# A change to a kernel

A Trainium2 kernel in raw Bass. Each change is traced through the code before it is run; then its result is given, and at the end why.

## The inputs

From the reference program:

~~~python
D_MODEL = 1024
BATCH = 1
SEQ = 1024
DEPTH = 1
GRID_W = 64
CTX_LEN = 256
HEAD_DIM = 64
DIFF_HEADS = 4
DIFF_V_DIM = 2 * HEAD_DIM
GQA_HEADS = 8
GQA_KV_HEADS = 2
MIX_WIDTH = DIFF_HEADS * DIFF_V_DIM + GQA_HEADS * HEAD_DIM
IN_SIZES = (DIFF_HEADS * 2 * HEAD_DIM, DIFF_HEADS * 2 * HEAD_DIM, DIFF_HEADS * DIFF_V_DIM,
            GQA_HEADS * HEAD_DIM, GQA_KV_HEADS * HEAD_DIM, GQA_KV_HEADS * HEAD_DIM)
IN_WIDTH = sum(IN_SIZES)
ROPE_THETA = 10000.0
Q_BLOCK = 128
N_EXPERTS = 64
N_GROUPS = 8
TOPK_GROUPS = 4
TOP_K = 8
EXPERT_DIM = 256
SHARED_DIM = 256
ROUTED_SCALE = 2.5
EXPERT_BLOCK = 256
N_MOD = 6
EPS = 1e-6
kernel_name = "hybrid_diffattn_gqa_moe_dit_block"
_drawn_inputs = setup_inputs
def setup_inputs(seed: int = 0) -> dict:
    key = jax.random.key(seed)
    ks = jax.random.split(key, 32)
    f32 = jnp.float32
    def nrm(k, shape, scale):
        return jax.random.normal(k, shape, f32) * scale
    def gain(k, shape):
        return 1.0 + 0.1 * jax.random.normal(k, shape, f32)
    L, D = DEPTH, D_MODEL
    return {
        "x": nrm(ks[0], (BATCH, SEQ, D), 1.0),
        "c": nrm(ks[1], (BATCH, D), 1.0),
        "ctx": nrm(ks[2], (BATCH, CTX_LEN, D), 1.0),
        "c_ctx": nrm(ks[3], (D,), 1.0),
        "w_mod": nrm(ks[4], (L, D, N_MOD * D), D ** -0.5),
        "b_mod": nrm(ks[5], (L, N_MOD * D), 0.02),
        "g_pre_mix": gain(ks[6], (L, D)),
        "g_post_mix": gain(ks[7], (L, D)),
        "w_in": nrm(ks[8], (L, D, IN_WIDTH), D ** -0.5),
        "q_norm_g": gain(ks[9], (L, HEAD_DIM)),
        "k_norm_g": gain(ks[10], (L, HEAD_DIM)),
        "lambda_q1": nrm(ks[11], (L, HEAD_DIM), 0.1),
        "lambda_k1": nrm(ks[12], (L, HEAD_DIM), 0.1),
        "lambda_q2": nrm(ks[13], (L, HEAD_DIM), 0.1),
        "lambda_k2": nrm(ks[14], (L, HEAD_DIM), 0.1),
        "subln_g": gain(ks[15], (L, DIFF_V_DIM)),
        "w_out": nrm(ks[16], (L, MIX_WIDTH, D), MIX_WIDTH ** -0.5),
        "g_pre_ffn": gain(ks[17], (L, D)),
        "g_post_ffn": gain(ks[18], (L, D)),
        "w_router": nrm(ks[19], (L, D, N_EXPERTS), D ** -0.5),
        "router_bias": nrm(ks[20], (L, N_EXPERTS), 0.01),
        "w_exp_gate": nrm(ks[21], (L, N_EXPERTS, D, EXPERT_DIM), D ** -0.5),
        "w_exp_up": nrm(ks[22], (L, N_EXPERTS, D, EXPERT_DIM), D ** -0.5),
        "w_exp_down": nrm(ks[23], (L, N_EXPERTS, EXPERT_DIM, D), EXPERT_DIM ** -0.5),
        "w_sh_gate": nrm(ks[24], (L, D, SHARED_DIM), D ** -0.5),
        "w_sh_up": nrm(ks[25], (L, D, SHARED_DIM), D ** -0.5),
        "w_sh_down": nrm(ks[26], (L, SHARED_DIM, D), SHARED_DIM ** -0.5),
    }
def setup_inputs(seed=0):
    import zlib
    import numpy as np
    out = dict(_drawn_inputs(seed))
    spreads = {}
    factors = {}
    for name, (base, spread) in spreads.items():
        noise = np.random.default_rng([zlib.crc32(name.encode()), seed]).standard_normal(out[name].shape)
        drawn = base * np.exp(spread * noise) if base else spread * noise
        out[name] = __import__('jax').numpy.asarray(drawn.astype(out[name].dtype))
    for name, factor in factors.items():
        out[name] = (out[name] * factor).astype(out[name].dtype)
    return out
~~~

## The kernel

This version passes the check below. Parts that the changes do not touch are left out, as marked.

~~~python
import math
from contextlib import ExitStack
import numpy as np
import concourse.bass as bass
from concourse import mybir
F32 = mybir.dt.float32
F32R = mybir.dt.float32r
BF16 = mybir.dt.bfloat16
I32 = mybir.dt.int32
U32 = mybir.dt.uint32
ALU = mybir.AluOpType
ACT = mybir.ActivationFunctionType
AX = mybir.AxisListType
P = 128
D = 1024
KD = D // P
SEQ, CTX = 1024, 256
NT, NC = SEQ // P, CTX // P
KT_N = NT + NC
KEYS = SEQ + CTX
HD = 64
DH, GH, GKV = 4, 8, 2
NP = 8
NH = 2 * NP
QKW = 1664
NHEADS = QKW // HD
VW = 640
INW = 2304
E, FE = 64, 256
NG, TOPG, TOPK = 8, 4, 8
GRID_W = 64
ROUTED_SCALE = 2.5
LAM_INIT = 0.8 - 0.6 * math.exp(-0.3 * 0)
EPS = 1e-6
BIG = 1e30
DIFF_V = 2 * HD
# ... lines 37 to 43 stand in the diff
class Build:
    def __init__(self, nc):
        self.nc = nc
    def sb(self, st, name, shape, dt=F32):
        return st.enter_context(self.nc.sbuf_tensor(name, shape, dt))
    def pb(self, st, name, shape, dt=F32):
        return st.enter_context(self.nc.psum_tensor(name, shape, dt))
    def sem(self, st, name):
        return st.enter_context(self.nc.semaphore(name))
def chain(eng, s, start=0):
    n = [0]
    def step(ins):
        n[0] += 1
        ins.then_inc(s, 1)
        eng.wait_ge(s, start + n[0])
    step.n = n
    return step
A2, B2, G1, G2 = range(4)
def front(b, a, ident, rows, nlam, mhalf, vv, q_d, k_d):
    nc = b.nc
    MC = 512
    EARLY, NM = 4, 6 * D // MC
    RAW, WR = 4, 10
    PRE = WR - KD
    QK = KD // 4
    CH = [(512, 512, "k", 0), (2048, 256, "kv", 8), (1024, 512, "v", 0), (1536, 512, "q", 8), (0, 512, "q", 0)]
    ORDER = list(range(NC, KT_N)) + list(range(NC))
    units = [(c, t) for c in range(len(CH)) for t in ORDER if t >= NC or CH[c][2] != "q"]
    NU = len(units)
    heads = {"k": 8, "kv": 2, "v": 0, "q": 8}
    turned = [n for n in range(NU) if heads[CH[units[n][0]][2]]]
    normed = [n for n in range(NU) if CH[units[n][0]][3] == 8]
    last_of = [max(n for n in range(NU) if units[n][0] == c) for c in range(len(CH))]
    first_of = [min(n for n in range(NU) if units[n][0] == c) for c in range(len(CH))]
    LAG = 2
    GROUPS = [(range(2, 6), 256), (range(6, 10), 768), (range(0, 2), 0)]
    XSLOT = {t: s for s, t in enumerate((2, 3, 4, 5, 6, 7))}
    XSLOT.update({8: 0, 9: 1, 0: 2, 1: 3})
    XORDER = (2, 3, 4, 5, 6, 7, 8, 9, 0, 1)
    def stored(u, j):
        return sum(32 if CH[units[turned[i]][0]][2] == "q" else 64 for i in range(u, j, 2))
    def group_of(t):
        return next(g for g in range(3) if t in GROUPS[g][0])
    def h_turns_in(n, k):
        if n == 0:
            return [(0, k + 2)] if k + 2 < KD else []
        if n in (2, 3) and k % 2 == 1:
            return [(1, (n - 2) * 4 + k // 2)]
        if 4 <= n < 8 and k in (2, 5):
            return [(2, (n - 4) * 2 + k // 4)]
        return []
    turns = [("h", 0, 0), ("h", 0, 1)]
    for n in range(NU + LAG):
        if n < NU:
            for k in range(KD):
                turns += [("h", g, j) for g, j in h_turns_in(n, k)]
        if n - LAG in turned:
            turns.append(("qk", n - LAG))
    turn_no = {what: i for i, what in enumerate(turns)}
    MODS = {8 + i: i for i in range(4 * (NM - EARLY))}
    SPREADS = {8 + 4 * i + 5: i for i in range(NM - EARLY)}
    LATER = [(G1, 0), (G1, 1), (B2, 0), (B2, 1), (A2, 0), (A2, 1), (G2, 0), (G2, 1)]
    with ExitStack() as ph:
        with ExitStack() as early:
            wm = b.sb(early, "w_mod_first", [P, EARLY, KD, MC])
        hH = b.sb(ph, "hT_high", [P, KD, KEYS], F32R)
        hL = b.sb(ph, "hT_low", [P, KD, KEYS], F32R)
        raw = b.sb(ph, "w_in_raw", [P, RAW, 512])
        wH = b.sb(ph, "w_in_high", [P, WR, 512], F32R)
        wL = b.sb(ph, "w_in_low", [P, WR, 512], F32R)
        wl = b.sb(ph, "w_mod_later", [P, 2, QK, MC])
        xs = vv[:].rearrange("p t n -> p (t n)")
        qk = b.sb(ph, "qk_rows", [P, 2, 512])
        t1 = b.sb(ph, "rope_a", [P, 2, 512])
        t2 = b.sb(ph, "rope_b", [P, 512])
        rt = b.sb(ph, "rope_table", [P, NT, 2, HD])
        sH = b.sb(ph, "turned_high", [P, 2, 4, P], F32R)
        sL = b.sb(ph, "turned_low", [P, 2, 4, P], F32R)
        ht = b.sb(ph, "h_exact", [P, 512])
        cp = b.sb(ph, "mod_part", [P, MC])
# ... lines 124 to 187 left out
        def _(pool):
# ... lines 189 to 192 left out
            def rstd(dst, src, w, done):
                nc.gpsimd.tensor_tensor(dst, src, mhalf[:, 16:16 + w], ALU.add).then_inc(s_pool, 1)
# ... lines 195 to 204 left out
            for r, g in ((G1, "g_post_mix"), (A2, "g_pre_ffn"), (G2, "g_post_ffn")):
                pool.dma_start(rows[:, r], a[g].broadcast_to([P, D])).then_inc(s_gains, 16)
# ... lines 207 to 212 left out
        def _(sp):
# ... lines 214 to 218 left out
            def load_w(c, k):
                m = c * KD + k
                src, w, _, _ = CH[c]
                if m >= RAW:
                    sp.wait_ge(s_wl, m - RAW + 1)
                sp.dma_start(raw[:, m % RAW, 0:w], a["w_in"][0, k * P:(k + 1) * P, src:src + w]).then_inc(s_raw[m % RAW], 16)
# ... lines 225 to 283 left out
        def _(act):
# ... lines 285 to 300 left out
            def w_high(c, k):
# ... lines 302 to 309 left out
                act.activation(wH[:, m % WR, 0:w], raw[:, m % RAW, 0:w], ACT.Copy).then_inc(s_wh, 1)
# ... lines 311 to 319 left out
            def turned_high(n):
# ... lines 321 to 326 left out
                act.activation(sH[:, j % 2, 0:pairs], psT[:, i % 2, 0:pairs * P].rearrange("p (j n) -> p j n", n=P), ACT.Copy,
                               scale=SCALE if kind == "q" else 1.0).then_inc(s_Th, 1)
            def out_chunk(n):
# ... lines 330 to 334 left out
                if kind == "v":
                    act.wait_ge(s_T, turn_no["h", 2, KD - 1] + 1)
                    act.activation(vv[:, t, 0:512], psC[:, n % 4], ACT.Copy).then_inc(s_che, 1)
# ... lines 338 to 341 left out
                if kind == "kv":
                    act.wait_ge(s_T, turn_no["h", 2, KD - 1] + 1)
                    act.activation(vv[:, t, 512:640], psC[:, n % 4, w:w + P], ACT.Copy)
                act.activation(qk[:, n % 2, 0:w], psC[:, n % 4, 0:w], ACT.Copy).then_inc(s_che, 1)
# ... lines 346 to 358 left out
            for n in range(NU + LAG):
# ... lines 360 to 378 left out
                if n in SPREADS and LATER[SPREADS[n]][0] == B2:
# ... lines 380 to 382 left out
                    act.activation(rows[:, r, half * MC:(half + 1) * MC], psB[:], ACT.Copy).then_inc(s_row, 1)
# ... lines 384 to 389 left out
        def _(dve):
# ... lines 391 to 405 left out
            step(nc.vector.tensor_tensor(lamt[:, 4:5], lamt[:, 3:4], lamt[:, 2:3], ALU.subtract))
# ... lines 407 to 423 left out
            def w_low(c, k):
                m, w = c * KD + k, CH[c][1]
                dve.wait_ge(s_wh, m + 1)
                nc.vector.tensor_tensor(wL[:, m % WR, 0:w], raw[:, m % RAW, 0:w], wH[:, m % WR, 0:w].bitcast(F32), ALU.subtract).then_inc(s_wl, 1)
            def h_low(g, k):
# ... lines 429 to 437 left out
                nc.vector.tensor_tensor(hL[:, k, at:at + w], ht[:, 0:w], hH[:, k, at:at + w].bitcast(F32), ALU.subtract).then_inc(s_Tl, 1)
            def turned_low(n):
# ... lines 440 to 443 left out
                nc.vector.scalar_tensor_tensor(sL[:, j % 2, 0:pairs], psT[:, i % 2, 0:pairs * P].rearrange("p (j n) -> p j n", n=P),
                                               SCALE if kind == "q" else 1.0, sH[:, j % 2, 0:pairs].bitcast(F32),
                                               ALU.mult, ALU.subtract).then_inc(s_Tl, 1)
# ... lines 447 to 495 left out
            for k in range(RAW):
                w_low(0, k)
# ... lines 498 to 501 left out
            for n in range(NU + LAG):
                if n < NU:
                    c, t = units[n]
                    if n == last_of[c] and c + 1 < len(CH):
                        for k in range(PRE, KD):
                            w_low(c + 1, k)
                    if n == first_of[c] + 4 and c + 1 < len(CH):
                        for k in range(PRE):
                            w_low(c + 1, k)
                    for k in range(KD):
                        if n == 0 and k % 2 == 0 and k // 2 + RAW < KD:
                            w_low(0, k // 2 + RAW)
# ... lines 514 to 526 left out
                if n in SPREADS and LATER[SPREADS[n]][0] != B2:
                    j = SPREADS[n]
                    r, half = LATER[j]
                    R = rows[:, r, half * MC:(half + 1) * MC]
# ... lines 531 to 537 left out
        def _(pe):
# ... lines 539 to 574 left out
            for n in range(NU + LAG):
                if n < NU:
# ... lines 577 to 581 left out
                    for k in range(KD):
# ... lines 583 to 587 left out
                        for i, (H, W) in enumerate(((hH, wH), (hL, wH), (hH, wL))):
# ... lines 589 to 612 left out
def attention(b, a, ident, rows, nlam, mhalf, moe, wa, vv, q_d, k_d, o_d, rows_d, slot_d):
    nc = b.nc
    mask, total, before, ones, first_row, token = moe
# ... lines 616 to 657 left out
    with ExitStack() as ph:
# ... lines 659 to 702 left out
        S = psS[:].rearrange("p b n -> p (b n)")
# ... lines 704 to 706 left out
        def _(sp):
# ... lines 708 to 716 left out
            sp.dma_start(rows_d, rows[0:1].rearrange("p r n -> p (r n)")).then_inc(s_later, 16)
# ... lines 718 to 781 left out
        def _(act):
# ... lines 783 to 801 left out
            def out_p(u, kt):
# ... lines 803 to 806 left out
                act.activation(pd[:, g % KEEP], pT(u, kt), ACT.Copy).then_inc(s_ev, 1)
            def out_o(u):
# ... lines 809 to 811 left out
                act.activation(oT[:], psO[:], ACT.Copy).then_inc(s_oT, 1)
# ... lines 813 to 827 left out
        def _(dve):
# ... lines 829 to 848 left out
            def finish(u):
# ... lines 850 to 860 left out
                else:
# ... lines 862 to 865 left out
                    dve.sem_inc(s_o, 1)
# ... lines 867 to 982 left out
def output_and_router(b, a, ident, rows, mhalf, moe, wa, p8, s_slots, o_d, x1_d, h2_d, y_d, slot_d):
    nc = b.nc
    mask, total, before, ones, first_row, token = moe
    NA = wa.shape[1]
    with ExitStack() as ph:
        wb = b.sb(ph, "w_out_rest", [P, KD - NA, D])
        wL = b.sb(ph, "w_out_low", [P, KD, D], F32R)
        wH = b.sb(ph, "w_out_high", [P, KD, D], F32R)
# ... lines 991 to 1001 left out
        yb = b.sb(ph, "y_shared", [P, D])
# ... lines 1003 to 1013 left out
        psY = b.pb(ph, "ps_y", [P, 2, 512])
        psD = b.pb(ph, "ps_d", [P, 2, 512])
        psR = b.pb(ph, "ps_r", [P, 512])
        psG = b.pb(ph, "ps_g", [P, 512])
        S = {n: b.sem(ph, "r_" + n) for n in (
            "weights", "rest", "wH", "wL", "T", "Te", "oL", "proj", "sqP", "rs1", "x1", "sqX", "rs2", "h2", "logit", "expR", "gu",
            "expG", "act", "down", "yout", "routed", "rows", "dve", "pool")}
# ... lines 1021 to 1043 left out
        def _(sp):
# ... lines 1045 to 1058 left out
            for t in range(NT + 2):
# ... lines 1060 to 1072 left out
                if t >= 2:
                    sp.wait_ge(S["yout"], (t - 1) * 2)
                    sp.dma_start(y_d[(t - 2) * P:(t - 1) * P, :], yb[:]).then_inc(s_ys, 16)
# ... lines 1076 to 1079 left out
        def _(pool):
# ... lines 1081 to 1094 left out
            for t in range(NT + 2):
# ... lines 1096 to 1098 left out
                if 2 <= t <= NT:
                    pool.wait_ge(S["rows"], t - 1)
                    place(pool, slot_d, p8, token, s_slots, t - 2)
        @block.scalar
        def _(act):
            def high(i):
# ... lines 1105 to 1107 left out
                act.activation(wH[:, k:k + 2, h * 512:(h + 1) * 512], raw_of(h, k), ACT.Copy).then_inc(S["wH"], 1)
            def out_T(what, dst, w=4):
                n = turn_no[what]
                act.wait_ge(S["T"], n + 1)
                act.activation(dst, psT[:, n % 2, 0:w * P].rearrange("p (k n) -> p k n", n=P), ACT.Copy).then_inc(S["Te"], 1)
# ... lines 1113 to 1117 left out
            def squares(t, h):
                act.wait_ge(S["proj"], 2 * t + h + 1)
                act.activation(junk[:, h * 512:(h + 1) * 512], psY[:, h], ACT.Square, scale=D ** -0.5,
# ... lines 1121 to 1126 left out
            def exps(t):
                act.wait_ge(S["gu"], t + 1)
                act.activation(ga[:], psG[:, 0:FE], ACT.Exp, scale=-1.0).then_inc(S["expG"], 1)
                act.wait_ge(S["logit"], t + 1)
                act.activation(sc[:], psR[:, 0:E], ACT.Exp, scale=-1.0).then_inc(S["expR"], 1)
            def y_out(t):
                for h in range(2):
# ... lines 1134 to 1136 left out
                    act.activation(yb[:, h * 512:(h + 1) * 512], psD[:, h], ACT.Copy).then_inc(S["yout"], 1)
# ... lines 1138 to 1142 left out
            for t in range(NT + 2):
# ... lines 1144 to 1147 left out
                if 1 <= t <= NT:
                    for g in range(2):
                        if t >= 2:
                            act.wait_ge(S["gu"], t - 1)
# ... lines 1152 to 1163 left out
        def _(dve):
            step = chain(dve, S["dve"])
            def low(i):
                h, k = CHUNKS[i]
                dve.wait_ge(S["wH"], i + 1)
                nc.vector.tensor_tensor(wL[:, k:k + 2, h * 512:(h + 1) * 512], raw_of(h, k),
                                        wH[:, k:k + 2, h * 512:(h + 1) * 512].bitcast(F32), ALU.subtract).then_inc(S["wL"], 1)
            def low_o(t):
                for g in range(2):
                    dve.wait_ge(S["Te"], copy_no["o", t, g] + 1)
                    nc.vector.tensor_tensor(oL[:, 4 * g:4 * g + 4], psT[:, turn_no["o", t, g] % 2].rearrange("p (k n) -> p k n", n=P),
                                            oH[:, 4 * g:4 * g + 4].bitcast(F32), ALU.subtract).then_inc(S["oL"], 1)
            def residual(t):
# ... lines 1177 to 1183 left out
                step(nc.vector.scalar_tensor_tensor(x1[:], psY[:].rearrange("p b n -> p (b n)"), m[:, 4:5], rows[:, G1], ALU.mult, ALU.mult))
                nc.vector.tensor_tensor(x1[:], x1[:], xr[:], ALU.add).then_inc(S["x1"], 1)
            def modulated(t):
# ... lines 1187 to 1194 left out
                step(nc.vector.scalar_tensor_tensor(H, by_row(x1[:]), m[:, 7:8], by_row(rows[:, A2]), ALU.mult, ALU.mult))
                nc.vector.tensor_tensor(H, H, by_row(rows[:, B2]), ALU.add).then_inc(S["h2"], 1)
            def shared_act(t):
# ... lines 1198 to 1200 left out
                step(nc.vector.tensor_tensor(gb[:], gb[:], psG[:, 0:FE], ALU.mult))
                nc.vector.tensor_tensor(ga[:], gb[:], psG[:, FE:2 * FE], ALU.mult).then_inc(S["act"], 1)
# ... lines 1203 to 1234 left out
            def slots(t):
# ... lines 1236 to 1242 left out
                nc.vector.tensor_copy(p8[:, t % 2], r8[:, 5]).then_inc(S["rows"], 1)
# ... lines 1244 to 1264 left out
        def _(pe):
            def free(n):
# ... lines 1267 to 1269 left out
                if kind == "r":
                    pe.wait_ge(S["rows"], t + 1)
# ... lines 1272 to 1275 left out
            def t8(kind, t, src):
                for g in range(2):
                    n = turn_no[kind, t, g]
                    free(n)
                    for k in range(4):
                        c = (4 * g + k) * P
                        last = nc.tensor.transpose(psT[:, n % 2, k * P:(k + 1) * P], src[:, c:c + P], ident[:])
# ... lines 1283 to 1289 left out
            def proj(t, h):
# ... lines 1291 to 1293 left out
                for k in range(KD):
                    if t == 0 and k % 2 == 0:
                        pe.wait_ge(S["wL"], CHUNKS.index((h, k)) + 1)
                    cols = slice(h * 512, (h + 1) * 512)
                    for j, (A, W) in enumerate(((oH, wH[:, k, cols]), (oH, wL[:, k, cols]), (oL, wH[:, k, cols]))):
                        last = nc.tensor.matmul(psY[:, h], A[:, k], W, start=(k + j == 0), stop=(k == KD - 1 and j == 2))
# ... lines 1300 to 1309 left out
            def gate_up(t):
                if t >= 1:
                    pe.wait_ge(S["act"], t)
                for k in range(KD):
                    last = nc.tensor.matmul(psG[:], hT[:, k], w_g[:, k], start=(k == 0), stop=(k == KD - 1))
                last.then_inc(S["gu"], 1)
# ... lines 1316 to 1354 left out
def load_expert(eng, a, wgu, wdn, s_w, n):
    u, s = n % WS, s_w[n % WS]
    eng.dma_start(wgu[:, u, :, 0:FE], a["w_exp_gate"][0, n].rearrange("(p k) n -> p k n", k=KD)).then_inc(s, 16)
    eng.dma_start(wgu[:, u, :, FE:], a["w_exp_up"][0, n].rearrange("(p k) n -> p k n", k=KD)).then_inc(s, 16)
    eng.dma_start(wdn[:, u], a["w_exp_down"][0, n].rearrange("(k p) n -> p k n", p=P)).then_inc(s, 16)
def routing_tables(b, a, ident, mask, total, tab, wgu, wdn, s_w, p8, token, s_slots, slot_d):
    nc = b.nc
    NM = (E - 1) // WS
    G = TABLE // P
    with ExitStack() as ph:
        part = b.sb(ph, "block_numbers", [P, G])
        step_row = b.sb(ph, "ring_steps", [P, NM])
        w = b.sb(ph, "table_work", [P, 4, E])
        one = b.sb(ph, "ones_row", [P, E])
        ones = b.sb(ph, "ones_bf", [P, P], BF16)
        ci = b.sb(ph, "count_int", [P, E], I32)
        wide = b.sb(ph, "block_work", [P, 2, G, E])
        col = b.sb(ph, "columns", [P, 8, G])
        cl = b.sb(ph, "block_columns", [P, 3, G])
        pc = b.pb(ph, "ps_count", [P, 512])
        pt = b.pb(ph, "ps_table", [P, 3, 512])
        s_cst = b.sem(ph, "t_const")
        s_col = b.sem(ph, "t_cols")
        s_pe = b.sem(ph, "t_counts_then_rows")
        s_dve = b.sem(ph, "t_dve")
        block = ph.enter_context(nc.Block())
        @block.sync
        def _(sp):
            sp.dma_start(part[:], a["k_part"]).then_inc(s_cst, 16)
            sp.dma_start(step_row[:], a["k_steps"].broadcast_to([P, NM])).then_inc(s_cst, 16)
            for n in range(PRE):
                load_expert(sp, a, wgu, wdn, s_w, n)
            sp.wait_ge(s_cst, 32)
        @block.gpsimd
        def _(pool):
            place(pool, slot_d, p8, token, s_slots, NT - 1)
        @block.tensor
        def _(pe):
            pe.wait_ge(s_dve, 1)
            nc.tensor.matmul(pc[:, 0:E], ones[:], total[:, (NT - 1) % 2], start=True, stop=False)
            nc.tensor.matmul(pc[:, 0:E], ones[:], mask[:], start=False, stop=True).then_inc(s_pe, 1)
            pe.wait_ge(s_col, 1)
            for c in range(3):
                for g in range(G):
                    last = nc.tensor.matmul(pt[0:1, c, g * P:(g + 1) * P], cl[:, c, g:g + 1], ident[:], start=True, stop=True)
            last.then_inc(s_pe, 1)
        @block.vector
        def _(dve):
            step = chain(dve, s_dve)
            nc.vector.memset(one[:], 1.0)
            step(nc.vector.memset(ones[:], 1.0))
            dve.wait_ge(s_pe, 1)
            cf, nb, cum, done = (w[:, j] for j in range(4))
            step(nc.vector.tensor_scalar_add(cf, pc[:, 0:E], P - 1.0))
            step(nc.vector.tensor_copy(ci[:], cf))
            step(nc.vector.tensor_single_scalar(ci[:], ci[:], 7, ALU.arith_shift_right))
            step(nc.vector.tensor_copy(nb, ci[:]))
            step(nc.vector.tensor_tensor_scan(cum, one[:], nb, 0.0, ALU.mult, ALU.add))
            last, sc, st, k, r0 = (col[:, j] for j in range(5))
            ex, base, sl = (cl[:, j] for j in range(3))
            wide_of = lambda row: row.unsqueeze(1).broadcast_to([P, G, E])
            cmp, t0 = wide[:, 0], wide[:, 1]
            dve.wait_ge(s_cst, 32)
            step(nc.vector.tensor_scalar_add(last[:, 0:1], cum[:, E - 1:E], -1.0))
            step(nc.vector.tensor_scalar(sc, part[:], last[:, 0:1], None, ALU.min))
            step(nc.vector.tensor_tensor(cmp, wide_of(cum), sc.unsqueeze(2).broadcast_to([P, G, E]), ALU.is_le))
            step(nc.vector.tensor_tensor(t0, cmp, wide_of(nb), ALU.mult))
            step(nc.vector.reduce_sum(ex, cmp, AX.X))
            step(nc.vector.reduce_sum(st, t0, AX.X))
            step(nc.vector.tensor_tensor(st, part[:], st, ALU.subtract))
            step(nc.vector.tensor_scalar(r0, st, float(P), float(SEQ), ALU.mult, ALU.min))
            step(nc.vector.tensor_scalar_add(r0, r0, 1.0))
            step(nc.vector.scalar_tensor_tensor(base, ex, float(SEQ), r0, ALU.mult, ALU.add))
            step(nc.vector.tensor_tensor(cmp[:, :, 0:NM], step_row[:].unsqueeze(1).broadcast_to([P, G, NM]),
                                         ex.unsqueeze(2).broadcast_to([P, G, NM]), ALU.is_le))
            step(nc.vector.reduce_sum(k, cmp[:, :, 0:NM], AX.X))
            nc.vector.scalar_tensor_tensor(sl, k, -float(WS), ex, ALU.mult, ALU.add).then_inc(s_col, 1)
            step(nc.vector.tensor_copy(tab[0:1, 3, 0:E], cum[0:1]))
            step(nc.vector.tensor_scalar_add(tab[0:1, 3, E:E + 1], tab[0:1, 3, E - 1:E], 1))
            step(nc.vector.tensor_single_scalar(tab[0:1, 3, E:E + 1], tab[0:1, 3, E:E + 1], 1, ALU.arith_shift_right))
            dve.wait_ge(s_pe, 2)
            for c in range(3):
                step(nc.vector.tensor_copy(tab[0:1, c], pt[0:1, c, 0:TABLE]))
def experts(b, a, ident, tab, wgu, wdn, s_w, s_slots, h2_d, y_d, slot_d):
    nc = b.nc
    NS = SPLIT // 2
    RING = 8
    with ExitStack() as ph:
# ... lines 1443 to 1449 stand in the diff
        dl = b.sb(ph, "w_down_low", [P, 2, D], F32R)
        ga = b.sb(ph, "e_gate_a", [P, FE])
        gb = b.sb(ph, "e_gate_b", [P, FE])
        aH = b.sb(ph, "e_actT_high", [P, 2, P], F32R)
        aL = b.sb(ph, "e_actT_low", [P, 2, P], F32R)
        yb = [b.sb(ph, f"e_y{u}", [P, D]) for u in range(2)]
        wt = [b.sb(ph, f"e_weight{u}", [P, 1]) for u in range(2)]
        ir = b.sb(ph, "e_index_ring", [P, RING], U32)
        zero = b.sb(ph, "e_zero", [P, D])
        gi = [b.sb(ph, f"e_gather_index{u}", [P, 1], U32) for u in range(2)]
        si = [b.sb(ph, f"e_target_index{u}", [P, 1], U32) for u in range(2)]
        psX = b.pb(ph, "ps_x", [P, 2, 512])
        psG = b.pb(ph, "ps_gu", [P, 512])
        psA = b.pb(ph, "ps_a", [P, 512])
# ... lines 1464 to 1470 stand in the diff
        def read(eng, c, at, hi):
            return eng.value_load(tab[0:1, c, ds(at, 1)], min_val=0, max_val=hi)
        def blocks(eng, body):
            turns = eng.value_load(tab[0:1, 3, E:E + 1], min_val=1, max_val=NBLK // 2)
            with eng.Fori(0, turns) as i:
                for u in range(2):
                    body(i, i * 2 + u, u)
            return turns
        @block.sync
        def _(sp):
            def landed(n):
                sp.wait_ge(s_w[n % WS], (n // WS + 1) * 48)
                sp.sem_inc(S["landed"], 1)
            landed(0)
            sp.wait_ge(s_gather[1], 16)
            for n in range(PRE, WS):
                load_expert(sp, a, wgu, wdn, s_w, n)
                landed(n - 1)
            for n in range(WS, E):
                done = read(sp, 3, n - WS, NBLK)
                sp.wait_ge(S["dn"], done * 2 + 1)
                load_expert(sp, a, wgu, wdn, s_w, n)
                landed(n - 1)
            landed(E - 1)
        @block.gpsimd
        def _(pool):
            def index(n, u):
                row = read(pool, 1, n, E * SEQ)
                pool.sem_inc(S["carry"], 1)
                pool.dma_start(ir[:, ds(n & (RING - 1), 1)], slot_d[ds(row, P), :]).then_inc(s_index[u], 16)
            def gather(n, turn, u, first=False):
                pool.wait_ge(s_index[u], turn * 16 + 16)
                if not first:
                    pool.wait_ge(S["xT"], n * 2 - 2)
                    pool.wait_ge(S["weight"], n - 1)
                pool.sem_inc(S["carry"], 1)
                nc.gpsimd.tensor_copy(gi[u][:], ir[:, ds(n & (RING - 1), 1)]).then_inc(S["rows"], 1)
                pool.wait_ge(S["rows"], n + 1)
# ... lines 1509 to 1522 stand in the diff
            for u in range(2):
                pool.wait_ge(s_slots[u], NT // 2 * TOPK * 16)
            index(0, 0)
            index(1, 1)
            for what in (xg[0], xg[1], zero):
                nc.gpsimd.memset(what[:], 0.0).then_inc(S["zeroed"], 1)
            pool.wait_ge(S["zeroed"], 3)
            gather(0, 0, 0, True)
            gather(1, 0, 1, True)
            for n in range(2, 6):
                if n >= 4:
                    pool.wait_ge(s_index[n % 2], n // 2 * 16)
                index(n, n % 2)
            for h in range(2):
# ... lines 1537 to 1542 stand in the diff
                pool.wait_ge(s_index[u], turns * 16 + 48)
            pool.wait_ge(S["scat"], turns * 32 + 32)
        @block.scalar
        def _(act):
            def ring(n):
                return read(act, 2, n, WS - 1)
# ... lines 1549 to 1556 stand in the diff
                for g in range(2):
                    k0, k1 = 4 * g, min(4 * g + 4, SPLIT)
                    act.wait_ge(S["xT"], n * 2 + (g + 1))
# ... lines 1560 to 1567 stand in the diff
                act.activation(gb[:], psG[:, 0:FE], ACT.Silu).then_inc(S["silu"], 1)
            def a_high(n):
                act.wait_ge(S["aTp"], n + 1)
                act.activation(aH[:], psA[:, 0:2 * P].rearrange("p (k n) -> p k n", n=P), ACT.Copy).then_inc(S["aH"], 1)
            def down_high(n, slot):
                act.wait_ge(S["dn"], n * 2 + 1)
                act.activation(dh[:], wdn[:, ds(slot, 1)].rearrange("p o k n -> p (o k) n"), ACT.Copy).then_inc(S["dh"], 1)
            def body(i, n, u):
                a_high(n)
                down_high(n, ring(n))
                w_high(n + 2, ring(n + 2))
# ... lines 1579 to 1588 stand in the diff
            w_high(1, ring(1))
            silu(0)
            x_high(1)
            blocks(act, body)
        @block.vector
        def _(dve):
            def ring(n):
                return read(dve, 2, n, WS - 1)
            def w_low(n, slot, js):
                for j in js:
                    dve.wait_ge(S["wH"], n * NS + (j + 1))
                    nc.vector.tensor_tensor(wL[:, 2 * j:2 * j + 2], wgu[:, ds(slot, 1), 2 * j:2 * j + 2].rearrange("p o k n -> p (o k) n"),
                                            wH[:, 2 * j:2 * j + 2].bitcast(F32), ALU.subtract).then_inc(S["wL"], 1)
            def x_low(n):
                for g in range(2):
                    k0, k1 = 4 * g, min(4 * g + 4, SPLIT)
                    dve.wait_ge(S["xH"], n * 2 + (g + 1))
                    if k1 > k0:
                        nc.vector.tensor_tensor(xL[:, k0:k1], psX[:, g, 0:(k1 - k0) * P].rearrange("p (k n) -> p k n", n=P),
                                                xH[:, k0:k1].bitcast(F32), ALU.subtract).then_inc(S["xL"], 1)
            def weight(n, turn, u):
                dve.wait_ge(s_gather[u], turn * 16 + 16)
                e = read(dve, 0, n, E - 1)
                nc.vector.tensor_scalar_add(wt[u][:], xg[u][:, ds(e + D, 1)], 0.0).then_inc(S["weight"], 1)
            def gate(n, u):
                dve.wait_ge(S["weight"], n + 1)
                dve.wait_ge(S["silu"], n + 1)
                nc.vector.scalar_tensor_tensor(ga[:], gb[:], wt[u][:, 0:1], psG[:, FE:2 * FE], ALU.mult, ALU.mult).then_inc(S["act"], 1)
            def a_low(n):
                dve.wait_ge(S["aH"], n + 1)
                nc.vector.tensor_tensor(aL[:], psA[:, 0:2 * P].rearrange("p (k n) -> p k n", n=P),
                                        aH[:].bitcast(F32), ALU.subtract)
            def down_low(n, slot):
                dve.wait_ge(S["dh"], n + 1)
                nc.vector.tensor_tensor(dl[:], wdn[:, ds(slot, 1)].rearrange("p o k n -> p (o k) n"),
                                        dh[:].bitcast(F32), ALU.subtract).then_inc(S["dl"], 1)
            def body(i, n, u):
                a_low(n)
                down_low(n, ring(n))
                slot = ring(n + 2)
                w_low(n + 2, slot, range(0, 1))
# ... lines 1630 to 1637 stand in the diff
            w_low(1, slot, range(0, 1))
# ... lines 1639 to 1645 stand in the diff
            def t_x(n, turn, u, head=False):
                pe.wait_ge(s_gather[u], turn * 16 + 16)
                for g in range(2):
                    if not head:
                        pe.wait_ge(S["xH"], n * 2 + (g - 1))
                        pe.wait_ge(S["xL"], n * 2 + (g - 1))
                    for k in range(4):
                        c = (4 * g + k) * P
                        last = nc.tensor.transpose(psX[:, g, k * P:(k + 1) * P], xg[u][:, c:c + P], ident[:])
                    last.then_inc(S["xT"], 1)
            def gate_up(n):
                slot = read(pe, 2, n, WS - 1)
# ... lines 1658 to 1672 stand in the diff
                pe.wait_ge(S["y"], n * 2 + 2)
                for h in range(2):
                    for j, (A, W) in enumerate(((aH, dh), (aH, dl), (aL, dh))):
                        for k in range(2):
                            last = nc.tensor.matmul(psY[:, h], A[:, k], W[:, k, h * 512:(h + 1) * 512],
                                                    start=(j + k == 0), stop=(j + k == 3))
                    last.then_inc(S["dn"], 1)
            def t_a(n):
                pe.wait_ge(S["act"], n + 1)
                for k in range(2):
                    last = nc.tensor.transpose(psA[:, k * P:(k + 1) * P], ga[:, k * P:(k + 1) * P], ident[:])
                last.then_inc(S["aTp"], 1)
            def body(i, n, u):
                gate_up(n + 1)
                t_x(n + 2, i + 1, u)
                down(n)
                t_a(n + 1)
            pe.sem_inc(S["dn"], 1)
            t_x(0, 0, 0, True)
            gate_up(0)
            t_x(1, 0, 1)
            t_a(0)
            blocks(pe, body)
def final(b, a, rows_d, mhalf, x1_d, y_d, out):
    nc = b.nc
    with ExitStack() as ph:
        yt = b.sb(ph, "y_tiles", [P, NT, D])
        xt = b.sb(ph, "x1_tiles", [P, NT, D])
        g2 = b.sb(ph, "gain_row", [P, D])
        junk = b.sb(ph, "f_square", [P, 2, D], BF16)
        ms = b.sb(ph, "f_mean", [P, 3, NT])
        s_y = [b.sem(ph, f"y_loaded{h}") for h in range(NT // 2)]
        s_x = b.sem(ph, "x1_loaded")
        s_sq = b.sem(ph, "f_sq")
        s_rs = b.sem(ph, "f_rs")
        s_o = b.sem(ph, "f_out")
        s_dve = b.sem(ph, "f_dve")
        s_st = b.sem(ph, "f_stored")
        block = ph.enter_context(nc.Block())
        @block.sync
        def _(sp):
            for h in range(NT // 2):
                sp.dma_start(yt[:, 2 * h:2 * h + 2], y_d[2 * h * P:(2 * h + 2) * P, :].rearrange("(t p) n -> p t n", p=P)).then_inc(s_y[h], 16)
            for t in range(NT):
                sp.wait_ge(s_o, t + 1)
                sp.dma_start(out[0, t * P:(t + 1) * P, :], yt[:, t]).then_inc(s_st, 16)
            sp.wait_ge(s_st, NT * 16)
        @block.scalar
        def _(act):
            act.dma_start(g2[:], rows_d[:, G2 * D:(G2 + 1) * D].broadcast_to([P, D])).then_inc(s_x, 16)
            act.dma_start(xt[:], x1_d.rearrange("(t p) n -> p t n", p=P)).then_inc(s_x, 16)
            for t in range(NT):
                act.wait_ge(s_y[t // 2], 16)
                if t >= 2:
                    act.wait_ge(s_sq, t - 1)
                act.activation(junk[:, t % 2], yt[:, t], ACT.Square, scale=D ** -0.5, accum_out=ms[:, 0, t:t + 1]).then_inc(s_sq, 1)
        @block.gpsimd
        def _(pool):
            for t in range(NT):
                pool.wait_ge(s_sq, t + 1)
                nc.gpsimd.tensor_tensor(ms[:, 1, t:t + 1], ms[:, 0, t:t + 1], mhalf[:, 16:17], ALU.add).then_inc(s_rs, 1)
                pool.wait_ge(s_rs, 2 * t + 1)
                nc.gpsimd.tensor_tensor(ms[:, 2, t:t + 1], ms[:, 1, t:t + 1], mhalf[:, 0:1], ALU.pow).then_inc(s_rs, 1)
        @block.vector
        def _(dve):
            step = chain(dve, s_dve)
            dve.wait_ge(s_x, 32)
            for t in range(NT):
                dve.wait_ge(s_rs, 2 * t + 2)
                step(nc.vector.scalar_tensor_tensor(yt[:, t], yt[:, t], ms[:, 2, t:t + 1], g2[:], ALU.mult, ALU.mult))
                nc.vector.tensor_tensor(yt[:, t], yt[:, t], xt[:, t], ALU.add).then_inc(s_o, 1)
def ds(start, size):
    return bass.ds(start, size)
def program(nc, a, out):
    b = Build(nc)
    q_d = nc.dram_tensor("q_scratch", [2, 2 * NP, HD, SEQ], F32).ap()
    k_d = nc.dram_tensor("k_scratch", [10, 2, HD, KEYS], F32).ap()
    o_d = nc.dram_tensor("o_scratch", [SEQ, D], F32).ap()
    x1_d = nc.dram_tensor("x1_scratch", [SEQ, D], F32).ap()
    h2_d = nc.dram_tensor("h2_scratch", [SEQ, D + E], F32).ap()
# ... lines 1753 to 1755 left out
    with ExitStack() as top:
# ... lines 1757 to 1764 left out
        with ExitStack() as kv:
            rows = b.sb(kv, "mod_rows", [P, 4, D])
            vv = b.sb(kv, "values", [P, KT_N, VW])
            front(b, a, ident, rows, nlam, mhalf, vv, q_d, k_d)
            moe = (mask, total, b.sb(kv, "before", [P, P], BF16), b.sb(kv, "ones", [P, P], BF16),
                   b.sb(kv, "first_rows", [P, E]), token)
            wa = b.sb(kv, "w_out_ahead", [P, AHEAD, D])
            attention(b, a, ident, rows, nlam, mhalf, moe, wa, vv, q_d, k_d, o_d, rows_d, slot_d)
            output_and_router(b, a, ident, rows, mhalf, moe, wa, p8, s_slots, o_d, x1_d, h2_d, y_d, slot_d)
        with ExitStack() as ex:
            tab = b.sb(ex, "block_table", [1, 4, TABLE], I32)
            wgu = b.sb(ex, "w_gate_up", [P, WS, KD, 2 * FE])
            wdn = b.sb(ex, "w_down", [P, WS, 2, D])
            s_w = [b.sem(ex, f"e_weights_loaded{u}") for u in range(WS)]
            routing_tables(b, a, ident, mask, total, tab, wgu, wdn, s_w, p8, token, s_slots, slot_d)
            experts(b, a, ident, tab, wgu, wdn, s_w, s_slots, h2_d, y_d, slot_d)
# ... lines 1781 to 1791 left out
def kernel(**inputs):
# ... lines 1793 to 1804 left out
    host["k_steps"] = np.arange(WS, E, WS, dtype=np.float32)[None, :(E - 1) // WS]
# ... lines 1806 to 1817 left out
~~~

## The check

Each version is built for the chip and then run in the instruction-level simulator with its race detector on. The run must end, and the outputs must be finite and agree with the reference within bounds. A version can fail by a data race, a semaphore race, a deadlock, NaN or inf, wrong values, a read of memory that it has not written, or a refusal by the build. The simulator fills memory that was never written with NaN and refuses most reads of bytes that still belong to an earlier tile. The race detector takes semaphore waits and drains, with what follows from them, as order. Queue order serves between TensorE's matmuls and transposes, except in the row-tile case below; on another engine it does not order a compute instruction's write after an earlier compute instruction's read, whatever the distance. It also counts as data races, when nothing orders them, two engines on one PSUM bank and 32-partition quadrant, reads included; two matmuls from different row tiles of one tiling mode into one bank and quadrant; and two Pool instructions in which different Q7 cores both read or both write the same 16 partitions, the cores being counted from each operand's start partition. A wait on an engine's compute instruction covers its earlier compute instructions. Most reads of SBUF or PSUM bytes last written under another tensor's name are refused, padding included.

## Change 1, to the kernel above

~~~diff
--- before.py
+++ after.py
@@ -37,7 +37,7 @@
 NBLK = SEQ * TOPK // P + E
 WS = 5
 TABLE = 2 * P
-SPLIT = 6
+SPLIT = 8
 AHEAD = 6
 PRE = 2
 SCALE = HD ** -0.5
@@ -1443,7 +1443,6 @@
         xg = [b.sb(ph, f"gathered{u}", [P, D + E]) for u in range(2)]
         xH = b.sb(ph, "gatheredT_high", [P, SPLIT, P], F32R)
         xL = b.sb(ph, "gatheredT_low", [P, SPLIT, P], F32R)
-        xN = b.sb(ph, "gatheredT", [P, KD - SPLIT, P])
         wH = b.sb(ph, "w_gate_up_high", [P, SPLIT, 2 * FE], F32R)
         wL = b.sb(ph, "w_gate_up_low", [P, SPLIT, 2 * FE], F32R)
         dh = b.sb(ph, "w_down_high", [P, 2, D], F32R)
@@ -1464,7 +1463,7 @@
         psY = b.pb(ph, "ps_ye", [P, 2, 512])
         S = {n: b.sem(ph, "e_" + n) for n in (
             "xT", "xH", "xL", "wH", "wL", "wused", "gu", "silu", "act", "aTp", "aH", "dh", "dl",
-            "dn", "y", "weight", "rows", "target", "scat", "landed", "carry", "zeroed")}
+            "dn", "y", "weight", "rows", "target", "wLp", "scat", "landed", "carry", "zeroed")}
         s_gather = [b.sem(ph, f"e_gathered{u}") for u in range(2)]
         s_index = [b.sem(ph, f"e_index_loaded{u}") for u in range(2)]
         block = ph.enter_context(nc.Block())
@@ -1509,14 +1508,21 @@
                 pool.sem_inc(S["carry"], 1)
                 pool.indirect_dma_start(xg[u][:], None, h2_d, bass.IndirectOffsetOnAxis(ap=gi[u][:, 0:1], axis=0),
                                         bounds_check=SEQ - 1, oob_is_err=False).then_inc(s_gather[u], 16)
+            def w_low_last(n):
+                slot = read(pool, 2, n, WS - 1)
+                pool.wait_ge(S["wH"], n * NS + NS)
+                pool.sem_inc(S["carry"], 1)
+                j = NS - 1
+                nc.gpsimd.tensor_tensor(wL[:, 2 * j:2 * j + 2], wgu[:, ds(slot, 1), 2 * j:2 * j + 2].rearrange("p o k n -> p (o k) n"),
+                                        wH[:, 2 * j:2 * j + 2].bitcast(F32), ALU.subtract).then_inc(S["wLp"], 1)
             def body(i, n, u):
                 gather(n + 4, i + 2, u)
                 index(n + 6, u)
+                w_low_last(n + 2)
+                nc.gpsimd.tensor_copy(si[u][:], ir[:, ds(n & (RING - 1), 1)]).then_inc(S["target"], 1)
+                pool.wait_ge(S["target"], n + 1)
+                pool.wait_ge(S["y"], n * 2 + 4)
                 pool.wait_ge(S["scat"], n * 16 + 32)
-                pool.sem_inc(S["carry"], 1)
-                nc.gpsimd.tensor_copy(si[u][:], ir[:, ds(n & (RING - 1), 1)]).then_inc(S["target"], 1)
-                pool.wait_ge(S["y"], n * 2 + 4)
-                pool.wait_ge(S["target"], n + 1)
                 pool.sem_inc(S["carry"], 1)
                 pool.indirect_dma_start(y_d, bass.IndirectOffsetOnAxis(ap=si[u][:, 0:1], axis=0), yb[u][:], None,
                                         bounds_check=SEQ + P - 1, compute_op=ALU.add).then_inc(S["scat"], 16)
@@ -1537,6 +1543,8 @@
                 pool.dma_start(y_d[SEQ + h * HD:SEQ + (h + 1) * HD, :], zero[0:HD]).then_inc(S["scat"], 16)
             gather(2, 1, 0)
             gather(3, 1, 1)
+            w_low_last(0)
+            w_low_last(1)
             turns = blocks(pool, body)
             for u in range(2):
                 pool.wait_ge(s_gather[u], turns * 16 + 32)
@@ -1549,8 +1557,10 @@
             def w_high(n, slot, head=False):
                 act.wait_ge(S["landed"], read(act, 0, n, E - 1) + 1)
                 for j in range(NS):
-                    if not head:
-                        act.wait_ge(S["wused"], n * NS + (j + 1 - NS))
+                    if not head and j < NS - 1:
+                        act.wait_ge(S["wused"], n * (NS - 1) + (j + 2 - NS))
+                    if not head and j == NS - 1:
+                        act.wait_ge(S["gu"], n)
                     act.activation(wH[:, 2 * j:2 * j + 2], wgu[:, ds(slot, 1), 2 * j:2 * j + 2].rearrange("p o k n -> p (o k) n"),
                                    ACT.Copy).then_inc(S["wH"], 1)
             def x_high(n, head=False):
@@ -1560,8 +1570,6 @@
                     if not head:
                         act.wait_ge(S["gu"], n)
                     src = psX[:, g].rearrange("p (k n) -> p k n", n=P)
-                    if k1 < 4 * g + 4:
-                        act.activation(xN[:, k1 - SPLIT:4 * g + 4 - SPLIT], src[:, k1 - 4 * g:], ACT.Copy)
                     act.activation(xH[:, k0:k1], src[:, 0:k1 - k0], ACT.Copy).then_inc(S["xH"], 1)
             def silu(n):
                 act.wait_ge(S["gu"], n + 1)
@@ -1579,10 +1587,9 @@
                 silu(n + 1)
                 x_high(n + 2)
                 act.wait_ge(S["scat"], n * 16 + 16)
-                act.wait_ge(S["dn"], n * 2 + 2)
-                act.activation(yb[u][:, 0:512], psY[:, 0], ACT.Copy).then_inc(S["y"], 1)
-                act.wait_ge(S["dn"], n * 2 + 3)
-                act.activation(yb[u][:, 512:1024], psY[:, 1], ACT.Copy).then_inc(S["y"], 1)
+                for h in range(2):
+                    act.wait_ge(S["dn"], n * 2 + (2 + h))
+                    act.activation(yb[u][:, h * 512:(h + 1) * 512], psY[:, h], ACT.Copy).then_inc(S["y"], 1)
             act.sem_inc(S["y"], 2)
             w_high(0, ring(0), True)
             x_high(0, True)
@@ -1630,8 +1637,8 @@
                 gate(n + 1, 1 - u)
                 weight(n + 2, i + 1, u)
                 x_low(n + 2)
-                w_low(n + 2, slot, range(1, NS))
-            w_low(0, ring(0), range(NS))
+                w_low(n + 2, slot, range(1, NS - 1))
+            w_low(0, ring(0), range(NS - 1))
             x_low(0)
             weight(0, 0, 0)
             slot = ring(1)
@@ -1639,7 +1646,7 @@
             gate(0, 0)
             weight(1, 0, 1)
             x_low(1)
-            w_low(1, slot, range(1, NS))
+            w_low(1, slot, range(1, NS - 1))
             blocks(dve, body)
         @block.tensor
         def _(pe):
@@ -1658,15 +1665,16 @@
                 pe.wait_ge(S["xH"], n * 2 + 2)
                 pe.wait_ge(S["xL"], n * 2 + 2)
                 for j in range(NS):
-                    pe.wait_ge(S["wL"], n * NS + (j + 1))
+                    if j < NS - 1:
+                        pe.wait_ge(S["wL"], n * (NS - 1) + (j + 1))
+                    else:
+                        pe.wait_ge(S["wLp"], n + 1)
                     for k in (2 * j, 2 * j + 1):
                         nc.tensor.matmul(psG[:], xH[:, k], wH[:, k], start=(k == 0), stop=False)
                         nc.tensor.matmul(psG[:], xH[:, k], wL[:, k], start=False, stop=False)
                         last = nc.tensor.matmul(psG[:], xL[:, k], wH[:, k], start=False, stop=(k == KD - 1))
-                    last.then_inc(S["wused"], 1)
-                for k in range(SPLIT, KD):
-                    last = nc.tensor.matmul(psG[:], xN[:, k - SPLIT], wgu[:, ds(slot, 1), k].rearrange("p o n -> p (o n)"),
-                                            start=False, stop=(k == KD - 1))
+                    if j < NS - 1:
+                        last.then_inc(S["wused"], 1)
                 last.then_inc(S["gu"], 1)
             def down(n):
                 pe.wait_ge(S["dl"], n + 1)
~~~

### Trace

1. The diff, in order.
   - `SPLIT` goes from 6 to 8, so `NS = SPLIT // 2` goes from 3 to 4. `xH`, `xL`, `wH` and `wL` grow to 8 slices, and `xN` goes.
   - A semaphore `wLp` is added.
   - Pool gains `w_low_last(n)`, which reads `wgu` and `wH`, writes `wL[:, 6:8]` and increments `wLp`. The Pool `body` calls it, and its `scat` wait moves behind the `si` copy.
   - Pool's prologue calls `w_low_last(0)` and `w_low_last(1)` after `gather(3, 1, 1)`.
   - ACT `w_high` waits on `wused` for j = 0..2 and on `gu` for j = 3. The `xN` copy goes from `x_high`. The `y` copies become a loop.
   - DVE `w_low` covers only j = 0..2.
   - PE `gate_up` waits on `wL` for j < 3 and on `wLp` for j = 3. `wused` rises 3 times per block. The direct `xN`/`wgu` matmuls go.

2. Space, in bytes per partition:
   - `tab` 4096, `wgu` 81920, `wdn` 40960 give 126976.
   - `xg` 8704, `xH`+`xL` 8192, `wH`+`wL` 32768, `dh`+`dl` 16384 give 193024.
   - `ga`+`gb` 2048, `aH`+`aL` 2048, `yb` 8192, `zero` 4096 give 209408, plus about 60 for the small tiles.
   - The Trainium skill's SBUF page puts about 208 KiB (212992) at a kernel's disposal, so some 3.5 KB remains for the outer tiles such as `ident` (512 if [P, P] fp32), `mask` and `total`. Their allocations are in left-out lines.
   - The printed buffers of `front` alone sum to 207872 beside the same outer tiles. Nothing printed shows an overflow.

3. `wused` arithmetic. For j < 3 the wait is `n * 3 + (j + 2 - 4)`, which is (n-1)*3 + j + 1. For n = 1, j = 0 that is 1, the first increment of `gate_up(0)`. For n = 5, j = 2 it is 15, the third increment of block 4. For j = 3, `S["gu"] >= n` means that `gate_up(n-1)` has ended. The counts match.

4. Is the Pool write of `wL[:, 6:8]` ordered after PE's reads of the previous block? Pool waits for `S["wH"] >= n * 4 + 4`. ACT made that increment only after `gu >= n`, so all matmuls of block n-1 were complete. The rewrite of `wH[:, 6:8]` also follows Pool's earlier read, because `gate_up(n-1)` waited for `wLp >= n`. Both hazards close.

5. Are the operands legal? `nc.gpsimd.tensor_tensor` takes three SBUF operands starting at partition 0, with no PSUM. `wgu` has landed because ACT waited on `landed` before `wH`. The reload of a slot waits on `dn`, which follows `gate_up` and so follows `wLp`. No fault shows here.

6. The moved `scat` wait: can Pool overwrite `si[u]` while scatter n-2 still reads it? Body n-1 waited for `scat >= (n-1)*16 + 32`, which is the two zero stores plus scatters 0..n-2. Scatter n-2 is therefore done before body n copies. `ir` slot n & 7 differs from the slot (n+6) & 7 being loaded. It closes.

7. PE accumulation. With four pairs k runs 0..7, `start` at k = 0, `stop` on the `xL` matmul at k = 7. That is one group in the `psG` bank. `psX` group 1 is now wholly copied to `xH[:, 4:8]` and subtracted into `xL[:, 4:8]`, so all eight slices are written before `gate_up` reads them.

8. Steady-state liveness of the new Pool step. Take body n = 2. `gather(6)` waits for `xT >= 10`, which is `t_x(4)` in PE body 2, behind `gate_up(3)`. That needs `wLp >= 4`, made by `w_low_last(3)` in Pool body 1, already passed. `w_low_last(4)` then needs `wH >= 20`, whose last chunk needs `gu >= 4`, which is `gate_up(3)`. The loop runs one step ahead, so it has no cycle once entered.

9. Is the prologue ahead in the same way? Pool's printed order is `gather(0, 0, 0, True)`, `gather(1, 0, 1, True)`, indices, zero stores, `gather(2, 1, 0)`, `gather(3, 1, 1)`, `w_low_last(0)`, `w_low_last(1)`.
   - `gather(2)` has `first` False, so it executes `pool.wait_ge(S["xT"], n * 2 - 2)`, which is `xT >= 2`, and `weight >= 1`. `t_x(0)` gives `xT` = 2, and `weight(0, 0, 0)` needs only `s_gather[0]` and DVE's own earlier items. It passes.
   - `gather(3)` waits for `xT >= 4` and `weight >= 2`.
   - PE's order is `t_x(0, 0, 0, True)`, `gate_up(0)`, `t_x(1, 0, 1)`, `t_a(0)`. Each `t_x` raises `xT` by 2, so 4 arrives only from `t_x(1)`, behind `gate_up(0)` on PE.
   - `gate_up(0)` at j = 3 executes `pe.wait_ge(S["wLp"], n + 1)`, which is `wLp >= 1`.
   - `wLp` is incremented only in `w_low_last`, and its first call stands after `gather(3)` on Pool.

10. Can anything break that ring? Pool stands at `xT >= 4` with `wLp` = 0, and PE stands at `wLp >= 1` with `xT` = 2. No other printed line increments either semaphore. The second wait of `gather(3)` leads to the same place: `weight(1, 0, 1)` follows `gate(0, 0)` on DVE, which needs `silu(0)`, which needs `gu >= 1`, the end of `gate_up(0)`. In the version before, `gate_up(0)` depended on ACT and DVE only, so Pool could stand in `gather(3)` until PE arrived. The ring holds no data-dependent term and exists for any routing.

11. Remaining places. ACT's `y` loop keeps the waits 2n+2 and 2n+3 and the same order. Without `xN`, `xH`'s increments still cover the `psX` reads by ACT, and `xL`'s cover those by DVE.

12. Weighing. The steady loop and the buffer ordering come out sound. Space is close but not shown to overflow. The prologue cycle between Pool's `gather(3)` and PE's `gate_up(0)` is met on every schedule, at the first block. The forecast is a deadlock.

Verdict before the run: it deadlocks (chance of passing: 3 in 100).

### Result

The version deadlocked.

~~~text
DeadlockException: Deadlock detected!
simulate(): machine quiescent with 18 timeline(s) still parked — deadlock:
  Core 0: PE waits for PL, PL waits for PE.
  The program has branches, so an instruction said to be still to come may never run.
  Core 0: PE is stuck at I-13390 (Matmult, kernel.py:1673): e_wLp (Sem237) is 0 and must be >= 1. PL I-12327 (TensorTensor, kernel.py:1516) would add 1, but comes 10 instructions after I-12309, where PL is stuck; 3 more instructions would add to it.
  Core 0: PL is stuck at I-12309 (EventSemaphore, just before kernel.py:1506): e_xT (Sem219) is 2 and must be >= 4. PE I-13402 (Matmult, kernel.py:1661) would add 1, but comes 10 instructions after I-13390, where PE is stuck; 5 more instructions wo
~~~

## Trying a fix

Steps 9 and 10 found this ring: PE has `e_wLp` 0 against 1 in `gate_up(0)`, and PL has `e_xT` 2 against 4 in `gather(3, 1, 1)`. The repair must put `w_low_last(0)` before `gather(3, 1, 1)`; `w_low_last(1)` may stay.

~~~diff
--- before.py
+++ after.py
@@ -1543,6 +1543,6 @@
                 pool.dma_start(y_d[SEQ + h * HD:SEQ + (h + 1) * HD, :], zero[0:HD]).then_inc(S["scat"], 16)
             gather(2, 1, 0)
+            w_low_last(0)
             gather(3, 1, 1)
-            w_low_last(0)
             w_low_last(1)
             turns = blocks(pool, body)
~~~

`w_low_last(0)` needs only `wH` at 4, which the head call of `w_high` gives without PE. `gate_up(0)` then ends, `t_x(1, 0, 1)` raises `xT` to 4, and `weight(1, 0, 1)` follows. `w_low_last(1)` still precedes `gate_up(1)`'s need, because `gather(3, 1, 1)` depends on nothing after `gate_up(1)`. Counts and space are unchanged. A race in the loop that the deadlock hid is the remaining risk; the printed waits close those examined. Chance of passing: 88 in 100.

The patched version passed the check.

The pass confirms the ring; the patched version was not run on a chip. The patch cures it without added order: `gather(3, 1, 1)` already needs `t_x(1, 0, 1)`, behind `gate_up(0)` and so `w_low_last(0)`. Nothing is given up. "must" is too strong: the printed lines also allow moving `t_x(1, 0, 1)` before `gate_up(0)` and `weight(1, 0, 1)` before `gate(0, 0)`, which was not run.

## Why change 1 failed

The rule comes from the code: an engine's waits execute in its program order, so two engines that each wait for an increment standing behind the other's wait never go on. Before the change DVE made the last pair of `wL`, and for block 0 it did so without waiting for Pool's `gather(3, 1, 1)`.

A chip would hang too (not run): the same waits are unsatisfiable there, and the Trainium skill's page on debugging hangs lists unsatisfiable semaphore waits as a cause.

The trace in hindsight. The forecast was right. Step 9 decided it by laying Pool's prologue order beside PE's, and step 10 confirmed that no other printed line raises either semaphore. Its words "depended on ACT and DVE only" hold for the semaphores on which the earlier `gate_up(0)` waited; through `t_x(0, 0, 0, True)` it also needed Pool's `gather(0, 0, 0, True)`, which stands before `gather(3, 1, 1)`, so the conclusion stands. The space sums recount to 209408 and 207872 bytes; the second is not of `front` alone, since it counts `rows` and `vv`, which `program` allocates. Step 2 depends on left-out outer allocations; the result settles that doubt, since the version was built and simulated. The finding of step 8, that the steady loop has no cycle, agrees with the pass of the patched version, which leaves the loop body unchanged.

To carry over. When part of a tile's production moves to another engine, check, in the prologue as well as in the loop, that no call of the new producer stands behind a wait that can be met only by instructions behind the wait for that call's result. A steady loop that runs a step ahead does not show that its prologue does.
